# A change to a kernel

A Trainium2 kernel in Tile for eight cores. Each change is traced through the code before it is run; then its result is given, and at the end why.

## The inputs

From the reference program:

~~~python
D_MODEL = 1024
BATCH = 1
SEQ = 256
DEPTH = 1
CTX_LEN = 256
GRID_W = 64
D_RNN = 1024
RNN_HEADS = 4
RNN_HEAD_DIM = D_RNN // RNN_HEADS
CONV_W = 4
LRU_C = 8.0
D_POOL = 1024
POOL_WINDOWS = (2, 4, 8, 16)
POOL_GROUP = D_POOL // len(POOL_WINDOWS)
IN_COLS = 2 * D_RNN + D_POOL + 2 * D_MODEL
N_EXPERTS = 32
TOP_K = 4
D_FF = 1024
SWIGLU_LIMIT = 7.0
SWIGLU_ALPHA = 1.702
EPS = 1e-6
kernel_name = 'hybrid_rglru_pool_moe_block'
_drawn_inputs = setup_float32
def setup_float32(seed: int = 0) -> dict:
    key = jax.random.key(0)
    ks = iter(jax.random.split(key, 40))
    f32 = jnp.float32
    L = DEPTH
    def nrm(shape, scale):
        return jax.random.normal(next(ks), shape, f32) * scale
    def gain(shape):
        return 1.0 + 0.05 * jax.random.normal(next(ks), shape, f32)
    u = jax.random.uniform(next(ks), (L, 2, D_RNN), f32, minval=0.9, maxval=0.999)
    a0 = u ** (1.0 / LRU_C)
    lam = jnp.log(a0) - jnp.log1p(-a0)
    return {
        'x': nrm((BATCH, SEQ, D_MODEL), 1.0),
        'c': nrm((BATCH, D_MODEL), 1.0),
        'ctx': nrm((BATCH, CTX_LEN, D_MODEL), 1.0),
        'c_ctx': nrm((D_MODEL,), 1.0),
        'w_mod': nrm((L, D_MODEL, 6 * D_MODEL), 0.5 * D_MODEL ** -0.5),
        'b_mod': nrm((L, 6 * D_MODEL), 0.02),
        'norm_pre_mix': gain((L, D_MODEL)),
        'norm_post_mix': gain((L, D_MODEL)),
        'norm_pre_ffn': gain((L, D_MODEL)),
        'norm_post_ffn': gain((L, D_MODEL)),
        'w_in': nrm((L, D_MODEL, IN_COLS), D_MODEL ** -0.5),
        'conv_w': nrm((L, CONV_W, D_RNN), CONV_W ** -0.5),
        'conv_b': nrm((L, D_RNN), 0.02),
        'lru_wa': nrm((L, 2, RNN_HEADS, RNN_HEAD_DIM, RNN_HEAD_DIM), RNN_HEAD_DIM ** -0.5),
        'lru_ba': nrm((L, 2, D_RNN), 0.02),
        'lru_wx': nrm((L, 2, RNN_HEADS, RNN_HEAD_DIM, RNN_HEAD_DIM), RNN_HEAD_DIM ** -0.5),
        'lru_bx': nrm((L, 2, D_RNN), 0.02),
        'lru_lambda': lam,
        'pool_w': nrm((L, len(POOL_WINDOWS), POOL_GROUP, POOL_GROUP), POOL_GROUP ** -0.5),
        'pool_scale': 1.0 + 0.1 * jax.random.normal(next(ks), (L, D_POOL), f32),
        'w_rnn_proj': nrm((L, D_RNN, D_MODEL), D_RNN ** -0.5),
        'w_pool_proj': nrm((L, D_POOL, D_MODEL), D_POOL ** -0.5),
        'w_out': nrm((L, D_MODEL, D_MODEL), D_MODEL ** -0.5),
        'router_w': nrm((L, D_MODEL, N_EXPERTS), D_MODEL ** -0.5),
        'router_b': nrm((L, N_EXPERTS), 0.01),
        'exp_w1': nrm((L, N_EXPERTS, D_MODEL, 2 * D_FF), D_MODEL ** -0.5),
        'exp_b1': nrm((L, N_EXPERTS, 2 * D_FF), 0.02),
        'exp_w2': nrm((L, N_EXPERTS, D_FF, D_MODEL), D_FF ** -0.5),
        'exp_b2': nrm((L, N_EXPERTS, D_MODEL), 0.02),
    }
def setup_float32(seed=0):
    import zlib
    import numpy as np
    out = dict(_drawn_inputs(seed))
    spreads = {}
    factors = {'norm_post_ffn': 4.13, 'lru_ba': 8.0, 'lru_bx': 8.0, 'exp_b1': 8.0, 'exp_b2': 8.0}
    for name, (base, spread) in spreads.items():
        noise = np.random.default_rng([zlib.crc32(name.encode()), seed]).standard_normal(out[name].shape)
        drawn = base * np.exp(spread * noise) if base else spread * noise
        out[name] = __import__('jax').numpy.asarray(drawn.astype(out[name].dtype))
    for name, factor in factors.items():
        out[name] = (out[name] * factor).astype(out[name].dtype)
    return out
def setup_inputs():
    return {k: jnp.asarray(v).astype(jnp.bfloat16) for k, v in setup_float32(0).items()}
~~~

## The kernel

This version passes the check below.

~~~python
import math
import concourse.bass as bass
import concourse.tile as tile
from concourse import mybir
F32 = mybir.dt.float32
BF = mybir.dt.bfloat16
ALU = mybir.AluOpType
ACT = mybir.ActivationFunctionType
ALL8 = (("core_a", "core_b", "hbm"))
PAIR = ("core_a", "core_b")
GROUPS = [list(range(8))]
C = 256
EPS = 1e-6
NW2 = 5
def input_shard_spec():
    return {
        "conv_w": (None, None, PAIR),
        "conv_b": (None, PAIR),
        "lru_wa": (None, None, PAIR, None, "hbm"),
        "lru_wx": (None, None, PAIR, None, "hbm"),
        "lru_ba": (None, None, ALL8),
        "lru_bx": (None, None, ALL8),
        "lru_lambda": (None, None, ALL8),
        "pool_w": (None, PAIR, None, "hbm"),
        "pool_scale": (None, ALL8),
        "w_rnn_proj": (None, None, ALL8),
        "w_pool_proj": (None, None, ALL8),
        "exp_w1": (None, ALL8, None, None),
        "exp_b1": (None, ALL8, None),
        "exp_w2": (None, ALL8, None, None),
        "exp_b2": (None, ALL8, None),
    }
def kernel(tc, ins, outs):
    import contextlib
    with contextlib.ExitStack() as st:
        _body(tc, ins, outs, st)
def _body(tc, ins, outs, st):
    nc = tc.nc
    V, S, G, T, SP = nc.vector, nc.scalar, nc.gpsimd, nc.tensor, nc.sync
    out = outs[0]
    pid_sp = nc.sync.partition_id()
    pid_v = nc.vector.partition_id()
    ET = mybir.EngineType
    st.enter_context(tc.manual_schedule(engines={ET.PE, ET.Activation, ET.DVE, ET.Pool, ET.SP}))
    pool = st.enter_context(tc.tile_pool(name="sb", bufs=1))
    wpool = st.enter_context(tc.tile_pool(name="wexp", bufs=8))
    pp = st.enter_context(tc.tile_pool(name="pp", bufs=8, space=bass.MemoryType.PSUM))
    def ps(shape, dt=F32):
        t = pp.tile([128, 512] if dt == F32 else [128, 1024], dt, tag="ps", name="ps")
        n = 1
        for s in shape[1:]:
            n *= s
        ap = t[: shape[0], :n]
        if len(shape) == 3:
            ap = ap.rearrange("p (a b) -> p a b", a=shape[1])
        elif len(shape) == 4:
            ap = ap.rearrange("p (a b c) -> p a b c", a=shape[1], b=shape[2])
        return ap
    phase_cm = tc.tile_pool(name="phA", bufs=1)
    phase = [phase_cm.__enter__()]
    def keep(name, shape, dt=F32):
        return pool.tile(shape, dt, name=name)
    def sb(name, shape, dt=F32, tag=None):
        return phase[0].tile(shape, dt, name=name, tag=tag or name)
    def ts(e, o, i, s1, s2=None, op0=ALU.mult, op1=None):
        if op1 is None:
            return e.tensor_scalar(out=o, in0=i, scalar1=s1, scalar2=None, op0=op0)
        return e.tensor_scalar(out=o, in0=i, scalar1=s1, scalar2=s2, op0=op0, op1=op1)
    def stt(o, i, s, j, op0, op1, accum=None, e=None):
        return (e or V).scalar_tensor_tensor(out=o, in0=i, scalar=s, in1=j, op0=op0, op1=op1, accum_out=accum)
    def tt(e, o, a, b, op):
        return e.tensor_tensor(out=o, in0=a, in1=b, op=op)
    def A(o, i, f, **kw):
        return S.activation(o, i, f, **kw)
    def bc(ap, n):
        return ap.unsqueeze(2).to_broadcast([ap.shape[0], ap.shape[1], n])
    def warm(n):
        p = ps([128, 512])
        for _ in range(n):
            T.matmul(p, onesb[:], wsrc[:], start=True, stop=True)
    def rows_of(src, dst):
        for c in range(4):
            V.tensor_copy(xz[:, 0, 2 * c:2 * c + 2, 32 * c:32 * c + 32], src[:, 2 * c:2 * c + 2])
        for c in range(4):
            tt(V, xz[:, 1, 2 * c:2 * c + 2, 32 * c:32 * c + 32], src[:, 2 * c:2 * c + 2],
               xz[:, 0, 2 * c:2 * c + 2, 32 * c:32 * c + 32], ALU.subtract)
        p = ps([128, 2, 128])
        for z in range(2):
            for c in range(4):
                for w in range(2):
                    T.matmul(p[:, z], xz[:, w, 2 * c + z], idb[:], start=c == 0 and w == 0, stop=c == 3 and w == 1)
        S.copy(dst[:], p.rearrange("p a b -> p (a b)"))
    xt = [sb("xt%d" % i, [128, 1024], BF) for i in range(4)]
    def load_x(i):
        src = ins["ctx"] if i < 2 else ins["x"]
        SP.dma_start(out=xt[i][:], in_=src[0, (i % 2) * 128:(i % 2) * 128 + 128, :])
    load_x(0)
    cvec = keep("cvec", [16, 128], BF)
    SP.dma_start(out=cvec[0:8, :], in_=ins["c"][0, :].rearrange("(k p) -> k p", p=128))
    SP.dma_start(out=cvec[8:16, :], in_=ins["c_ctx"][:].rearrange("(k p) -> k p", p=128))
    for i in range(1, 4):
        load_x(i)
    wm = ins["w_mod"][0].rearrange("(k p) n -> p k n", p=128)
    wmA = sb("wmA", [128, 8, 256], BF)
    SP.dma_start(out=wmA[:], in_=wm[:, :, bass.ds(pid_sp * 256, 256)])
    vec1 = keep("vec1", [56, 128], BF)
    vec2 = keep("vec2", [12, 128], BF)
    vec3 = keep("vec3", [5, 128], BF)
    vec4 = keep("vec4", [24, 128], BF)
    VR = {}
    def load_vec(nm, ap, n):
        v = 0 if nm in ("b_mod", "n_prem") else 3 if nm.startswith("n_") else 2 if nm in ("ba", "bx", "pscale") else 1
        row = sum(m for w, _, m in VR.values() if w == v)
        SP.dma_start(out=(vec1, vec2, vec3, vec4)[v][row:row + n, :], in_=ap)
        VR[nm] = (v, row, n)
    load_vec("b_mod", ins["b_mod"][0].rearrange("(k p) -> k p", p=128), 48)
    wi = ins["w_in"][0].rearrange("(k p) n -> p k n", p=128)
    pair = pid_sp // 2
    w_xr = sb("w_xr", [128, 8, 256], BF)
    SP.dma_start(out=w_xr[:], in_=wi[:, :, bass.ds(pair * 256, 256)])
    load_vec("n_prem", ins["norm_pre_mix"][0].rearrange("(k p) -> k p", p=128), 8)
    w_g = sb("w_g", [128, 3, 8, 128], BF)
    SP.dma_start(out=w_g[:, 0], in_=wi[:, :, bass.ds(pid_sp * 128 + 1024, 128)])
    load_vec("conv_w", ins["conv_w"][0].rearrange("a (k p) -> (a k) p", p=128), 8)
    w_lru = sb("w_lru", [128, 2, 2, 2, 128], BF)
    SP.dma_start(out=w_lru[:, 0], in_=ins["lru_wa"][0, :, 0].rearrange("d (j p) n -> p d j n", p=128))
    load_vec("lam", ins["lru_lambda"][0], 2)
    SP.dma_start(out=w_lru[:, 1], in_=ins["lru_wx"][0, :, 0].rearrange("d (j p) n -> p d j n", p=128))
    load_vec("conv_b", ins["conv_b"][0].rearrange("(k p) -> k p", p=128), 2)
    SP.dma_start(out=w_g[:, 1], in_=wi[:, :, bass.ds(pid_sp * 128 + 3072, 128)])
    load_vec("ba", ins["lru_ba"][0], 2)
    SP.dma_start(out=w_g[:, 2], in_=wi[:, :, bass.ds(pid_sp * 128 + 4096, 128)])
    load_vec("bx", ins["lru_bx"][0], 2)
    w_xp = sb("w_xp", [128, 8, 256], BF)
    SP.dma_start(out=w_xp[:], in_=wi[:, :, bass.ds(pair * 256 + 2048, 256)])
    load_vec("pscale", ins["pool_scale"][:, :], 1)
    w_grp = sb("w_grp", [128, 2, 128], BF)
    SP.dma_start(out=w_grp[:], in_=ins["pool_w"][0, 0].rearrange("(p j) n -> p j n", p=128))
    wmB = sb("wmB", [128, 8, 512], BF)
    for h in range(2):
        SP.dma_start(out=wmB[:, 4 * h:4 * h + 4], in_=wm[:, 4 * h:4 * h + 4, bass.ds(pid_sp * 512 + 2048, 512)])
    load_vec("n_postm", ins["norm_post_mix"][0].rearrange("(k p) -> k p", p=128), 8)
    w_pr = sb("w_pr", [128, 2, 8, 128], BF)
    SP.dma_start(out=w_pr[:, 1], in_=ins["w_pool_proj"][0].rearrange("(p k) n -> p k n", p=128))
    load_vec("n_pref", ins["norm_pre_ffn"][0].rearrange("(k p) -> k p", p=128), 8)
    SP.dma_start(out=w_pr[:, 0], in_=ins["w_rnn_proj"][0].rearrange("(p k) n -> p k n", p=128))
    load_vec("n_postf", ins["norm_post_ffn"][0].rearrange("(k p) -> k p", p=128), 8)
    xor = keep("xor", [32, 1024], BF)
    w_r = keep("w_r", [128, 8, 32], BF)
    b_r = keep("b_r", [1, 32], BF)
    w_o = sb("w_o", [128, 1024], BF)
    b1r = keep("b1r", [128, 128], BF)
    b2t = keep("b2t", [4, 1024], BF)
    SMALL = [(w_o[:], ins["w_out"][0, bass.ds(pid_sp * 128, 128), :]),
             (w_r[:], ins["router_w"][0].rearrange("(k p) n -> p k n", p=128)),
             (xor[0:16, :], ins["x"][0, bass.ds(pid_sp * 16, 16), :]),
             (xor[16:32, :], ins["x"][0, bass.ds(pid_sp * 16 + 128, 16), :]),
             (b_r[:], ins["router_b"][:, :]),
             (b1r[0:64, :], ins["exp_b1"][0].rearrange("e (k p) -> (e k) p", p=128)),
             (b2t[:], ins["exp_b2"][0])]
    SEQ = [("1", 0, q) for q in range(4)]
    for e in range(1, 4):
        SEQ += [("1", e, 0), ("1", e, 1), ("2", e - 1, 0), ("1", e, 2), ("2", e - 1, 1), ("1", e, 3)]
    SEQ[-2:] = [("1", 3, 3), ("2", 2, 1), ("2", 3, 0), ("2", 3, 1)]
    wt = {}
    last = []
    wpools = [wpool]
    state = {"next": 0, "used": 0}
    def load(dst, src, depth):
        ins_ = SP.dma_start(out=dst, in_=src)
        if len(last) >= depth:
            tc.add_manual_dep(ins_.ins, last[-depth].ins.name,
                              mybir.DependencyInfo(mybir.DependencyClass.Sync, mybir.DependencyReason.DATA), reason="queue depth")
        last.append(ins_)
        if SMALL:
            dst, src = SMALL.pop(0)
            SP.dma_start(out=dst, in_=src)
    def load_next(depth):
        i = state["next"]
        state["next"] += 1
        layer, e, q = SEQ[i]
        src_pool = wpools[0 if i % (8 + NW2) < 8 else 1]
        if layer == "1":
            t = src_pool.tile([128, 2, 8, 256], BF, tag="we", name="we")
            w1e = ins["exp_w1"][0, e].rearrange("(k p) n -> p k n", p=128)
            for g in range(2):
                for h in range(2):
                    load(t[:, g, 4 * h:4 * h + 4], w1e[:, 4 * h:4 * h + 4, g * 1024 + q * 256:g * 1024 + q * 256 + 256], depth)
        else:
            t = src_pool.tile([128, 8, 512], BF, tag="we", name="we")
            w2e = ins["exp_w2"][0, e].rearrange("(k p) n -> p k n", p=128)
            if (e, q) == (3, 1):
                t = t[:].rearrange("p k (c n) -> p (k c n)", c=2).rearrange("p (c k n) -> p c k n", c=2, k=8)
                for c in range(2):
                    for h in range(2):
                        load(t[:, c, 4 * h:4 * h + 4], w2e[:, 4 * h:4 * h + 4, 512 + 256 * c:768 + 256 * c], depth)
            else:
                for h in range(4):
                    load(t[:, 2 * h:2 * h + 2], w2e[:, 2 * h:2 * h + 2, q * 512:(q + 1) * 512], depth)
        wt[SEQ[i]] = t
    def used(n):
        state["used"] += n
        while state["next"] < min(24, state["used"] + 8 + NW2):
            load_next(8)
    for i in range(8):
        load_next(4)
    modA = keep("modA", [128, 8, 4])
    modB = keep("modB", [128, 8, 4])
    ypa = keep("ypa", [128, 8, 256], BF)
    yra = keep("yra", [128, 8, 256], BF)
    mo = keep("mo", [128, 8, 256], BF)
    vt = keep("vt", [128, 2, 1088], BF)
    ccm = tc.collective(replica_groups=GROUPS, shared_outs=[t[:] for t in (modA, modB, ypa, yra, mo, vt)], sems=6)
    cc = ccm.__enter__()
    def gather(k, dst, src, **kw):
        n = cc.remote_dma_broadcast_einops(dst, src, remote_sem=cc.sems[k], **kw)
        cc.wait_inc(cc.sems[k], n, acquire=[dst])
    S.preload_act_table_set("exp_and_others")
    idf = keep("idf", [128, 128])
    G.memset(idf[:], 0.0)
    G.affine_select(out=idf[:], in_=idf[:], compare_op=ALU.not_equal, fill=1.0, base=0,
                    pattern=[[-1, 128]], channel_multiplier=1)
    dpq = sb("dpq", [128, 128])
    G.iota(dpq[:], pattern=[[-1, 128]], base=0, channel_multiplier=1, allow_small_or_imprecise_dtypes=True)
    ql = sb("ql", [128, 2, 64])
    G.iota(ql[:], pattern=[[0, 2], [1, 64]], base=0, channel_multiplier=0, allow_small_or_imprecise_dtypes=True)
    idb = keep("idb", [128, 128], BF)
    G.tensor_copy(idb[:], idf[:])
    blk = sb("blk", [128, 2, 64])
    G.memset(blk[:], 1.0)
    G.affine_select(out=blk[:], in_=blk[:], compare_op=ALU.is_ge, fill=0.0, base=0,
                    pattern=[[-64, 2], [0, 64]], channel_multiplier=1)
    G.affine_select(out=blk[:], in_=blk[:], compare_op=ALU.is_ge, fill=0.0, base=63,
                    pattern=[[64, 2], [0, 64]], channel_multiplier=-1)
    pick = keep("pick", [128, 64], BF)
    G.memset(pick[:], 0.0)
    G.tensor_copy(pick[0:64, :], idf[0:64, 0:64])
    G.memset(pick[64:65, :], 1.0)
    xpad = sb("xpad", [128, 2, 2, 260], BF)
    G.memset(xpad[:], 0.0)
    tri = keep("tri", [128, 128], BF)
    G.memset(tri[:], 1.0)
    G.affine_select(out=tri[:], in_=tri[:], compare_op=ALU.is_gt, fill=0.0, base=0,
                    pattern=[[1, 128]], channel_multiplier=-1)
    iot = keep("iot", [128, C], BF)
    G.iota(iot[:], pattern=[[1, C]], base=0, channel_multiplier=0, allow_small_or_imprecise_dtypes=True)
    wtab = sb("wtab", [128, 4])
    for g in range(4):
        V.memset(wtab[:, g:g + 1], float(1 << g))
    epst = keep("epst", [128, 2])
    V.memset(epst[:, 0:1], EPS)
    V.memset(epst[:, 1:2], 4 * EPS)
    onesb = keep("onesb", [128, 128], BF)
    V.memset(onesb[:], 1.0)
    wsrc = keep("wsrc", [128, 512], BF)
    V.memset(wsrc[:], 0.0)
    V.memset(b1r[64:128, :], 0.0)
    V.memset(b1r[64:65, :], 1.0)
    onesf = keep("onesf", [1, 32])
    V.memset(onesf[:], 1.0)
    hw = sb("hw", [128, 1])
    V.tensor_copy(hw[:], wtab[:, bass.ds(pid_v // 2, 1)])
    cs = sb("cs", [16, 128])
    A(cs[:], cvec[:], ACT.Tanh, scale=0.5)
    S.preload_act_table_set("natural_log_exp_and_others")
    pm1 = sb("pm1", [128, 128])
    pm2 = sb("pm2", [128, 128])
    pmi = sb("pmi", [128, 128])
    blk_f = blk[:].rearrange("p a b -> p (a b)")
    ql_f = ql[:].rearrange("p a b -> p (a b)")
    pmh = sb("pmh", [128, 128], BF)
    pml = sb("pml", [128, 128], BF)
    def pool_matrix():
        tt(V, pm1[:], pm1[:], blk_f, ALU.mult)
        ts(V, pm2[:], ql_f, hw[:], 64.0, ALU.add, ALU.min)
        ts(V, pmi[:], ql_f, hw[:], 0.0, ALU.subtract, ALU.max)
        tt(V, pm2[:], pm2[:], pmi[:], ALU.subtract)
        V.reciprocal(pmi[:], pm2[:])
        tt(V, pm1[:], pm1[:], pmi[:], ALU.mult)
        tt(V, pm1[:], pm1[:], idf[:], ALU.subtract)
        V.tensor_copy(pmh[:], pm1[:])
        tt(V, pml[:], pm1[:], pmh[:], ALU.subtract)
    ts(V, pm1[:], dpq[:], hw[:], 0.0, ALU.add, ALU.is_ge)
    ts(V, pm2[:], dpq[:], hw[:], 0.0, ALU.subtract, ALU.is_lt)
    stt(cs[:], cs[:], 1.0, cvec[:], ALU.add, ALU.mult)
    tt(V, pm1[:], pm1[:], pm2[:], ALU.mult)
    warm(7)
    p = ps([128, 16])
    T.transpose(p, cs[:], idf[0:16, 0:16])
    cT = sb("cT", [128, 8, 2, 2], BF)
    csf = sb("csf", [128, 2, 8])
    ts(V, csf[:], p.rearrange("p (a k) -> p a k", a=2), 0.5)
    cs2 = csf[:].rearrange("p a k -> p k a")
    V.tensor_copy(cT[:, :, 0, :], cs2)
    tt(V, cT[:, :, 1, :], cs2, cT[:, :, 0, :], ALU.subtract)
    ssq = sb("ssq", [128, 4])
    junk = sb("junk", [128, 1024], BF)
    junk2 = sb("junk2", [128, 1024], BF)
    for i in range(4):
        if i % 2 == 0:
            A(junk[:], xt[i][:], ACT.Square, accum_out=ssq[:, i:i + 1])
        else:
            stt(junk2[:], xt[i][:], 1.0, xt[i][:], ALU.mult, ALU.mult, accum=ssq[:, i:i + 1])
    rs0 = sb("rs0", [128, 4])
    A(rs0[:], ssq[:], ACT.Ln, scale=1.0 / 1024, bias=epst[:, 0:1])
    A(rs0[:], rs0[:], ACT.Exp, scale=-0.5)
    warm(6)
    p = ps([128, 2, 2, 2])
    for j in range(2):
        for k in range(8):
            T.matmul(p[:, j].rearrange("p a b -> p (a b)"), wmA[:, k, j * 128:(j + 1) * 128],
                     cT[:, k].rearrange("p a b -> p (a b)"), start=k == 0, stop=k == 7)
    mA = sb("mA", [128, 2, 2])
    mAh = sb("mAh", [128, 2, 2])
    V.tensor_copy(mAh[:], p[:, :, 0, :])
    tt(V, mA[:], mAh[:], p[:, :, 1, :], ALU.add)
    warm(3)
    xn = []
    for i in range(4):
        t = sb("xn%d" % i, [128, 1024], BF)
        ts(V, t[:], xt[i][:], rs0[:, i:i + 1])
        xn.append(t)
    gather(0, modA[:], mA[:].rearrange("p a b -> p (a b)"), repeat="R p f -> S p R f")
    groups = ((0, 1), (2, 3), (4, 5), (6,), (7,))
    pus = {}
    for grp in groups:
        p = ps([128, len(grp), 4, 128], BF)
        for z, k in enumerate(grp):
            for i in range(4):
                T.transpose(p[:, z, i], xn[i][:, k * 128:(k + 1) * 128], idb[:])
            pus[k] = p[:, z]
        if grp[0] == 2:
            p = ps([128, 56], BF)
            T.transpose(p, vec1[:], idb[0:56, 0:56])
            par1 = keep("par1", [128, 56])
            V.tensor_copy(par1[:], p)
    p = ps([128, 12], BF)
    T.transpose(p, vec2[:], idb[0:12, 0:12])
    par2 = keep("par2", [128, 12])
    par3 = keep("par3", [128, 5])
    par4 = keep("par4", [128, 24])
    pars = (par1, par2, par3, par4)
    def PV(nm, i=None):
        v, r, n = VR[nm]
        return pars[v][:, r:r + n] if i is None else pars[v][:, r + i:r + i + 1]
    mAf = sb("mAf", [128, 16, 2])
    gA = sb("gA", [128, 8, 2])
    tt(V, mAf[:], modA[:].rearrange("p r (j b) -> p (r j) b", j=2), bc(PV("b_mod")[:, 0:16], 2), ALU.add)
    stt(gA[:], mAf[:, 8:16, :], 1.0, bc(PV("n_prem"), 2), ALU.add, ALU.mult)
    uT = sb("uT", [128, 8, 512], BF)
    pxr = [ps([128, 2, 256]) for _ in range(2)]
    for k in (0, 2, 1, 4, 3, 5, 6, 7):
        for h, mi in ((0, 1), (1, 0)):
            src = pus[k][:, 2 * h:2 * h + 2].rearrange("p a b -> p (a b)")
            dst = uT[:, k, h * 256:(h + 1) * 256]
            if k in (2, 3, 6):
                A(dst, src, ACT.Identity, bias=mAf[:, k, mi:mi + 1], scale=gA[:, k, mi:mi + 1])
            else:
                ts(V, dst, src, gA[:, k, mi:mi + 1], mAf[:, k, mi:mi + 1], ALU.mult, ALU.add)
    for n, k in enumerate((0, 2, 1, 4, 3, 5, 6, 7)):
        for j in range(2):
            T.matmul(pxr[j].rearrange("p a b -> p (a b)"), w_xr[:, k, j * 128:(j + 1) * 128], uT[:, k], start=n == 0, stop=n == 7)
    V.tensor_copy(par2[:], p)
    pool_matrix()
    kneg = sb("kneg", [128, 2])
    kpos = sb("kpos", [128, 2])
    t1 = sb("t1", [128, 2])
    t2 = sb("t2", [128, 2])
    A(t1[:], PV("lam"), ACT.Abs)
    A(t1[:], t1[:], ACT.Exp, scale=-1.0)
    A(t1[:], t1[:], ACT.Ln, bias=1.0)
    S.preload_act_table_set("exp_and_others")
    hb = sb("hb", [128, 4])
    dg = sb("dg", [128, 4, 2, 128], BF)
    for j in range(2):
        for i in range(4):
            ts(G, dg[:, i, j], idf[:], PV("conv_w", 2 * i + j), 1.0, ALU.mult, ALU.mult)
    V.tensor_copy(xpad[:, 0, :, 2:258], pxr[0])
    S.copy(xpad[:, 1, :, 2:258], pxr[1])
    ts(V, t2[:], PV("lam"), -1.0, 0.0, ALU.mult, ALU.max)
    tt(V, t1[:], t1[:], t2[:], ALU.add)
    ts(V, kneg[:], t1[:], -4.0)
    ts(V, kpos[:], t1[:], 4.0)
    p = ps([128, 5], BF)
    T.transpose(p, vec3[:], idb[0:5, 0:5])
    V.tensor_copy(par3[:], p)
    ts(V, hb[:, 0:2], PV("ba"), 0.5)
    ts(V, hb[:, 2:4], PV("bx"), 0.5)
    ul = uT[:, :, 256:512]
    def gate_mm(q):
        p = ps([128, 256])
        for k in range(8):
            T.matmul(p, w_g[:, q, k], ul[:, k], start=k == 0, stop=k == 7)
        return p
    pg = gate_mm(0)
    gh = sb("gh", [128, 256])
    S.copy(gh[:], pg)
    xc = sb("xc", [128, 2, 512], BF)
    for j in range(2):
        p = ps([128, 2, 256])
        for i in range(4):
            T.matmul(p, dg[:, i, j], xpad[:, j, :, i:i + 256], start=i == 0, stop=i == 3)
        pf = p.rearrange("p a b -> p (a b)")
        if j == 0:
            ts(V, xc[:, j], pf, PV("conv_b", j), None, ALU.add)
        else:
            A(xc[:, j], pf, ACT.Identity, bias=PV("conv_b", j))
    g2 = sb("g2", [128, 256])
    tt(G, g2[:], gh[:], gh[:], ALU.mult)
    ts(G, g2[:], g2[:], 0.044715, 1.0, ALU.mult, ALU.add)
    tt(G, g2[:], g2[:], gh[:], ALU.mult)
    ts(G, gh[:], gh[:], 0.5, 0.0, ALU.mult, ALU.add)
    eye16 = keep("eye16", [128, 16], BF)
    G.memset(eye16[:], 0.0)
    for r in range(8):
        G.affine_select(out=eye16[:], in_=eye16[:], compare_op=ALU.not_equal, fill=1.0,
                        base=-16 * r, pattern=[[-1, 16]], channel_multiplier=1)
    selz = keep("selz", [128, 2, 4, 128], BF)
    G.memset(selz[:], 0.0)
    same32 = keep("same32", [128, 128])
    G.memset(same32[:], 0.0)
    for b in range(-3, 4):
        G.affine_select(out=same32[:], in_=same32[:], compare_op=ALU.not_equal, fill=1.0,
                        base=32 * b, pattern=[[-1, 128]], channel_multiplier=1)
    for i in range(2):
        for c in range(4):
            G.tensor_copy(selz[:, i, c, 32 * c + 16 * i:32 * c + 16 * i + 16], eye16[:])
    xz = keep("xz", [128, 2, 8, 128], BF)
    G.memset(xz[:], 0.0)
    xo = sb("xo", [128, 512], BF)
    V.tensor_copy(xo[:], xc[:, bass.ds(pid_v % 2, 1), :].rearrange("p a b -> p (a b)"))
    gt3 = []
    def sig_gate(q):
        p = gate_mm(q)
        sg = sb("sg%d" % q, [128, 256])
        A(sg[:], p, ACT.Tanh, scale=0.5)
        gt3.append(sg)
    ga, gi, aa, a2, th = [], [], [], [], []
    def lru_mm(q, dr):
        gt = sb("ga%d" % dr, [128, 512], F32, tag="xt%d" % dr) if q == 0 else sb("gi%d" % dr, [128, 512], BF)
        p = ps([128, 512])
        for j in range(2):
            T.matmul(p, w_lru[:, q, dr, j], xc[:, j], start=j == 0, stop=j == 1)
        A(gt[:], p, ACT.Tanh, scale=0.5, bias=hb[:, 2 * q + dr:2 * q + dr + 1])
        (ga, gi)[q].append(gt)
    lru_mm(0, 0)
    lru_mm(0, 1)
    for dr in range(2):
        t = sb("aa%d" % dr, [128, 512], F32, tag="xt%d" % (2 + dr))
        A(t[:], ga[dr][:], ACT.Exp, scale=kneg[:, dr:dr + 1], bias=kneg[:, dr:dr + 1])
        aa.append(t)
        t = sb("th%d" % dr, [128, 512], F32, tag="xn%d" % dr)
        A(t[:], ga[dr][:], ACT.Tanh, scale=kpos[:, dr:dr + 1], bias=kpos[:, dr:dr + 1])
        th.append(t)
        t = sb("a2%d" % dr, [128, 512], F32, tag="xn%d" % (2 + dr))
        tt(V, t[:], aa[dr][:], aa[dr][:], ALU.mult)
        stt(t[:], t[:], 1.0, th[dr][:], ALU.add, ALU.mult)
        a2.append(t)
    for dr in range(2):
        lru_mm(1, dr)
        stt(gi[dr][:], gi[dr][:], 1.0, xo[:], ALU.add, ALU.mult)
    S.preload_act_table_set("sqrt_and_others")
    for dr in range(2):
        A(a2[dr][:], a2[dr][:], ACT.Sqrt, scale=0.25)
    S.preload_act_table_set("exp_and_others")
    A(g2[:], g2[:], ACT.Tanh, scale=0.7978845608028654)
    sig_gate(1)
    sig_gate(2)
    xpt = sb("xpt", [128, 2, 256], BF)
    pxp = ps([128, 2, 256])
    for i in range(2):
        for k in range(8):
            T.matmul(pxp[:, i], uT[:, k, 256 + i * 128:384 + i * 128], w_xp[:, k], start=k == 0, stop=k == 7)
    V.tensor_copy(xpt[:], pxp)
    pB = ps([128, 4, 2])
    for j in range(4):
        for k in range(8):
            T.matmul(pB[:, j], wmB[:, k, j * 128:(j + 1) * 128], cT[:, k, :, 0], start=k == 0, stop=k == 7)
    mB = sb("mB", [128, 4])
    mBh = sb("mBh", [128, 4])
    V.tensor_copy(mBh[:], pB[:, :, 0])
    tt(V, mB[:], mBh[:], pB[:, :, 1], ALU.add)
    gather(1, modB[:], mB[:], repeat="R p f -> S p R f")
    hst = []
    for dr in range(2):
        if dr:
            stt(gh[:], g2[:], 1.0, gh[:], ALU.add, ALU.mult)
        b_ = sb("bb%d" % dr, [128, 512], F32, tag="xt%d" % dr)
        tt(V, b_[:], a2[dr][:], gi[dr][:], ALU.mult)
        hs = sb("hs%d" % dr, [128, 512], F32, tag="xn%d" % dr)
        if dr == 0:
            V.tensor_tensor_scan(hs[:], aa[dr][:], b_[:], 0.0, ALU.mult, ALU.add)
        else:
            V.tensor_tensor_scan(hs[:, 0:256][:, ::-1], aa[dr][:, 0:256][:, ::-1], b_[:, 0:256][:, ::-1], 0.0, ALU.mult, ALU.add)
            V.tensor_tensor_scan(hs[:, 256:512][:, ::-1], aa[dr][:, 256:512][:, ::-1], b_[:, 256:512][:, ::-1], hs[:, 0:1], ALU.mult, ALU.add)
        hst.append(hs)
    yp = sb("yp", [128, 256], BF)
    dT = sb("dT", [128, 2, 256], BF)
    p = ps([128, 2, 256])
    for j in range(2):
        for i in range(2):
            o = p[:, j, i * 128:(i + 1) * 128]
            T.matmul(o, xpt[:, i, j:256:2], pmh[:], start=True, stop=False)
            T.matmul(o, xpt[:, i, j:256:2], pml[:], start=False, stop=True)
    S.copy(dT[:], p)
    p = ps([128, 256])
    for j in range(2):
        T.matmul(p, w_grp[:, j], dT[:, j], start=j == 0, stop=j == 1)
    A(yp[:], p, ACT.Copy, scale=PV("pscale"))
    gather(2, ypa[:], yp[:], repeat="R (a k) f -> S (R a) k f", sizes={"k": 8})
    S.preload_act_table_set("natural_log_exp_and_others")
    yr = sb("yr", [128, 256], BF)
    hsum = sb("hsum", [128, 256])
    tt(V, hsum[:], hst[0][:, 256:512], hst[1][:, 256:512], ALU.add)
    tt(V, yr[:], hsum[:], gh[:], ALU.mult)
    gather(3, yra[:], yr[:], repeat="R (a k) f -> S (R a) k f", sizes={"k": 8})
    warm(8)
    p = ps([128, 24], BF)
    T.transpose(p, vec4[:], idb[0:24, 0:24])
    V.tensor_copy(par4[:], p)
    mBf = keep("mBf", [128, 32])
    tt(V, mBf[:], modB[:].rearrange("p r j -> p (r j)"), PV("b_mod")[:, 16:48], ALU.add)
    g1c, sh2c, sc2c, g2c = (mBf[:, 8 * q:8 * q + 8] for q in range(4))
    G1 = keep("G1", [128, 8])
    tt(V, G1[:], g1c, PV("n_postm"), ALU.mult)
    G2 = keep("G2", [128, 8])
    stt(G2[:], sc2c, 1.0, PV("n_pref"), ALU.add, ALU.mult)
    G3 = keep("G3", [128, 8])
    tt(V, G3[:], g2c, PV("n_postf"), ALU.mult)
    G3b = sb("G3b", [128, 8, 32])
    V.tensor_copy(G3b[:], bc(G3[:], 32))
    wrf = keep("wrf", [128, 8, 32])
    wrs = keep("wrs", [128, 8, 32])
    V.tensor_copy(wrf[:], w_r[:])
    tt(V, wrs[:], wrf[:], bc(G2[:], 32), ALU.mult)
    brf = keep("brf", [1, 32])
    V.tensor_copy(brf[:], b_r[:])
    shb = sb("shb", [128, 8, 32])
    V.tensor_copy(shb[:], bc(sh2c, 32))
    p = ps([32, 32])
    for k in range(8):
        T.matmul(p, shb[:, k], wrf[:, k], start=k == 0, stop=False)
    T.matmul(p, onesf[:], brf[:], start=False, stop=True)
    loff = keep("loff", [32, 32])
    S.copy(loff[:], p)
    xoT = keep("xoT", [128, 8, 32])
    p = ps([128, 8, 32], BF)
    for k in range(8):
        T.transpose(p[:, k], xor[:, k * 128:(k + 1) * 128], idb[0:32, 0:32])
    S.copy(xoT[:], p)
    b1g = keep("b1g", [128, 4, 8])
    p = ps([128, 4, 16], BF)
    T.transpose(p.rearrange("p a b -> p (a b)"), b1r[0:64, :], idb[0:64, 0:64])
    ts(V, b1g[:], p[:, :, 0:8], 1.702)
    mg = sb("mg", [128, 256], BF)
    mt = []
    for q, yy in ((1, ypa), (0, yra)):
        p = ps([128, 256])
        for r in range(8):
            T.matmul(p, w_pr[:, q, r], yy[:, r], start=r == 0, stop=r == 7)
        m_ = sb("mt%d" % q, [128, 256])
        stt(m_[:], gt3[q][:], 1.0, p, ALU.add, ALU.mult)
        mt.append(m_)
    tt(V, mg[:], mt[0][:], mt[1][:], ALU.add)
    v3 = "p (i s q) -> p i s q"
    ms = sb("ms", [128, 8, 8, 2, 16], BF)
    for b in range(4):
        p = ps([128, 2, 256])
        for z in range(2):
            T.matmul(p[:, z], w_o[:, (2 * b + z) * 128:(2 * b + z + 1) * 128], mg[:], start=True, stop=True)
        for z in range(2):
            dst = ms[:, :, 2 * b + z].rearrange("p s i q -> p i s q")
            src = p[:, z].rearrange(v3, i=2, s=8)
            if b % 2 == 0:
                V.tensor_copy(dst, src)
            else:
                S.copy(dst, src)
    gather(4, mo[:], ms[:].rearrange("p s k i q -> p s (k i q)"), rearrange="R p S f -> S p R f")
    G3r = keep("G3r", [128, 256])
    rows_of(G3b, G3r)
    phase_cm.__exit__(None, None, None)
    wpools.append(st.enter_context(tc.tile_pool(name="wexp2", bufs=NW2, reuse_waits="tile")))
    phase[0] = st.enter_context(tc.tile_pool(name="phB", bufs=1, reuse_waits="tile"))
    for i in range(8, 8 + NW2):
        load_next(4)
    warm(6)
    x1T = keep("x1T", [128, 8, 32])
    gls = []
    for q in range(3):
        gls.append([sb("%s%d" % (nm, q), [128, C]) for nm in ("gl", "thm", "ln")[1:]])
        G.memset(gls[q][0][:], 0.0)
        G.memset(gls[q][1][:], 0.0)
    actT = [sb("actT%d" % q, [128, 8, C], BF) for q in range(2)]
    yTs = [sb("yT%d" % q, [128, 4, C], BF) for q in range(2)]
    ysb = [sb("ysb%d" % t, [128, 1024], BF) for t in range(2)]
    G.memset(ysb[1][:], 0.0)
    for q in range(2):
        G.memset(yTs[q][:], 0.0)
    pm = ps([128, 8, 32])
    for r in range(8):
        T.matmul(pm.rearrange("p a b -> p (a b)"), idb[:], mo[:, r], start=r == 0, stop=r == 7)
    sq1 = sb("sq1", [128, 8, 32], BF)
    A(sq1[:], pm, ACT.Square)
    p = ps([128, 32])
    for k in range(8):
        T.matmul(p, onesb[:], sq1[:, k], start=k == 0, stop=k == 7)
    warm(5)
    mgn = sb("mgn", [128, 8, 32])
    tt(V, mgn[:], pm, bc(G1[:], 32), ALU.mult)
    rs1 = sb("rs1", [128, 32])
    A(rs1[:], p, ACT.Ln, scale=1.0 / 1024, bias=epst[:, 1:2])
    A(rs1[:], rs1[:], ACT.Exp, scale=-0.5)
    tt(V, mgn[:], mgn[:], rs1[:].unsqueeze(1).to_broadcast([128, 8, 32]), ALU.mult)
    tt(V, x1T[:], mgn[:], xoT[:], ALU.add)
    sq2 = sb("sq2", [128, 8, 32], BF)
    A(sq2[:], x1T[:], ACT.Square)
    x1b = sb("x1b", [128, 8, 32], BF)
    V.tensor_copy(x1b[:], x1T[:])
    p2 = ps([32, 1])
    for k in range(8):
        T.matmul(p2, sq2[:, k], onesb[:, 0:1], start=k == 0, stop=k == 7)
    pl = ps([32, 32])
    for k in range(8):
        T.matmul(pl, x1T[:, k], wrs[:, k], start=k == 0, stop=k == 7)
    pv = [ps([32, 4, 128], BF) for _ in range(2)]
    for k in range(8):
        T.transpose(pv[k // 4][:, k % 4], x1b[:, k], idb[:])
    rs2 = sb("rs2", [32, 1])
    A(rs2[:], p2, ACT.Ln, scale=1.0 / 1024, bias=epst[0:32, 0:1])
    A(rs2[:], rs2[:], ACT.Exp, scale=-0.5)
    snd = sb("snd", [32, 1088], BF)
    pvf = [t.rearrange("p a b -> p (a b)") for t in pv]
    lg = sb("lg", [32, 32])
    stt(lg[:], pl, rs2[:], loff[:], ALU.mult, ALU.add)
    top8 = sb("top8", [32, 8])
    V.max(out=top8[:], in_=lg[:])
    ngm = sb("ngm", [32, 1])
    ts(V, ngm[:], top8[:, 0:1], -1.0)
    ex = sb("ex", [32, 32])
    A(ex[:], lg[:], ACT.Exp, bias=ngm[:])
    A(snd[:, 512:1024], pvf[1], ACT.Copy, scale=rs2[:])
    ts(V, snd[:, 0:512], pvf[0], rs2[:])
    exm = sb("exm", [32, 32])
    den = sb("den", [32, 1])
    stt(exm[:], lg[:], top8[:, 3:4], ex[:], ALU.is_ge, ALU.mult, accum=den[:])
    V.reciprocal(den[:], den[:])
    ts(V, snd[:, 1024:1056], exm[:], den[:])
    stt(snd[:, 1056:1088], exm[:], den[:], snd[:, 1024:1056], ALU.mult, ALU.subtract)
    gather(5, vt[:], snd[:], repeat="R (i q) f -> S (R q) i f", sizes={"i": 2})
    ccm.__exit__(None, None, None)
    S.preload_act_table_set("silu_and_others")
    x1r = sb("x1r", [128, 256])
    rows_of(x1T, x1r)
    warm(3)
    PIECES = ((0, 512), (512, 256), (768, 256))
    fr = [sb("fr%d" % j, [128, 2, n], BF) for j, (_, n) in enumerate(PIECES)]
    oall = sb("oall", [128, 2, 1024], BF)
    ccm = tc.collective(replica_groups=GROUPS, shared_outs=[t[:] for t in fr + [oall]], sems=7)
    cc2 = ccm.__enter__()
    def gather2(k, dst, src, **kw):
        n = cc2.remote_dma_broadcast_einops(dst, src, remote_sem=cc2.sems[k], **kw)
        cc2.wait_inc(cc2.sems[k], n, acquire=[dst])
    wloc = sb("wloc", [128, 2, 4])
    V.tensor_copy(wloc[:], vt[:, :, bass.ds(pid_v * 4 + 1024, 4)])
    mloc = sb("mloc", [128, 2, 4], BF)
    ts(V, mloc[:], wloc[:], 0.0, None, ALU.is_gt)
    pcn = ps([1, 4])
    for i in range(2):
        T.matmul(pcn, onesb[:, 0:1], mloc[:, i], start=i == 0, stop=i == 1)
    p = ps([128, 2, 4])
    T.matmul(p[:, 0], tri[:], mloc[:, 0], start=True, stop=True)
    T.matmul(p[:, 1], tri[:], mloc[:, 1], start=True, stop=False)
    T.matmul(p[:, 1], onesb[:], mloc[:, 0], start=False, stop=True)
    warm(3)
    slot = sb("slot", [128, 2, 4])
    ts(V, slot[:], mloc[:], -4096.0, 4096.0, ALU.mult, ALU.add)
    I32 = mybir.dt.int32
    cnti = sb("cnti", [1, 8], I32)
    ts(V, cnti[:, 0:4], pcn, 4.0, float(C), ALU.add, ALU.min)
    V.tensor_scalar(out=cnti[:, 0:4], in0=cnti[:, 0:4], scalar1=0x1FC, scalar2=None, op0=ALU.bitwise_and)
    tt(V, slot[:], slot[:], p, ALU.add)
    why = "the counts are clamped where they are computed"
    shp = {}
    KINDS = {0: [], 20: [], 4: [(C, 2)], 8: [], 12: [(128, 4)], 16: [(128, 2)]}
    def load_shapes(eng, engine, cols, kinds):
        _, vals = nc.values_load_multi_w_load_instructions(
            cnti[0:1, cols], engines=[engine], min_val=1, max_val=512, skip_runtime_bounds_check_because=why)
        es = [c % 4 for c in range(cols.start, cols.stop)]
        for kind in kinds:
            for e in es:
                shp[eng, kind + e] = eng.shape_register(kind + e)
            eng.move_shape([shp[eng, kind + e] for e in es], [[(0 if kind == 20 else 1, v)] + KINDS[kind] for v in vals])
    load_shapes(T, ET.PE, slice(0, 1), [0, 20])
    load_shapes(S, ET.Activation, slice(0, 1), [0])
    def dyn(ap, eng, j):
        return ap.shape_from_register(shp[eng, j])
    sel = sb("sel", [128, 2, 4, C], BF)
    def select(e):
        for i in range(2):
            ts(V if e < 2 else G, sel[:, i, e], iot[:], slot[:, i, e:e + 1], None, ALU.is_equal)
    select(0)
    ovf = sb("ovf", [1, 4])
    ts(V, ovf[:], pcn, 128.0, 127.0, ALU.is_gt, ALU.mult)
    ts(V, cnti[:, 4:8], ovf[:], 1.0, None, ALU.add)
    load_shapes(V, ET.DVE, slice(0, 1), [0])
    selws = [sb("selw%d" % q, [128, 2, C], BF) for q in range(2)]
    def combine_select(e):
        for i in range(2):
            ts(G, selws[e % 2][:, i], iot[:], slot[:, i, e:e + 1], whalf[:, i, e:e + 1], ALU.is_equal, ALU.mult)
    vgs = {}
    def dispatch(e, bs):
        if e not in vgs:
            vgs[e] = sb("vg", [128, 8, C], BF, tag="vg%d" % (e % 2))
        vg = vgs[e]
        for b in bs:
            p = ps([128, 2, C])
            for z in range(2):
                k = 2 * b + z
                for i in range(2):
                    T.matmul(dyn(p[:, z], T, e), vt[:, i, k * 128:(k + 1) * 128], dyn(sel[:, i, e], T, e), start=i == 0, stop=i == 1)
            for z in range(2):
                k = 2 * b + z
                if b % 2 == 0:
                    ts(V, dyn(vg[:, k], V, e), dyn(p[:, z], V, e), G2[:, k:k + 1], sh2c[:, k:k + 1], ALU.mult, ALU.add)
                else:
                    A(dyn(vg[:, k], S, e), dyn(p[:, z], S, e), ACT.Identity, bias=sh2c[:, k:k + 1], scale=G2[:, k:k + 1])
    dispatch(0, range(4))
    warm(4)
    select(1)
    wlo = sb("wlo", [128, 2, 4])
    V.tensor_copy(wlo[:], vt[:, :, bass.ds(pid_v * 4 + 1056, 4)])
    tt(V, wloc[:], wloc[:], wlo[:], ALU.add)
    whalf = sb("whalf", [128, 2, 4])
    ts(V, whalf[:], wloc[:], 1.0 / 1.702)
    pf4 = [[ps([128, 512]) for _ in range(2)] for _ in range(2)]
    pcT = sb("pcT", [128, 4, 2, 256], BF)
    combT = sb("combT", [4, 256], BF)
    def combine_matrix(e):
        p = ps([128, 2, 2, 128], BF)
        for t in range(2):
            for i in range(2):
                T.transpose(p[:, t, i], selws[e % 2][:, i, t * 128:(t + 1) * 128], idb[:])
        S.copy(pcT[:, e], p.rearrange("p t i b -> p t (i b)"))
    def combine_weights():
        p = ps([4, 2, 128])
        for i in range(2):
            T.transpose(p[:, i], wloc[:, i], idf[:])
        S.copy(combT[:], p.rearrange("p a b -> p (a b)"))
    def combine_start():
        for i in range(2):
            for h in range(2):
                T.matmul(pf4[i][h], combT[:, i * 128:(i + 1) * 128], b2t[:, 512 * h:512 * h + 512], start=True, stop=False, skip_group_check=True)
    acts = {}
    TOP = 11.914 / (1.0 + math.exp(-11.914))
    def layer1(e, q):
        acts[e] = actT[e % 2]
        w = wt["1", e, q]
        for z in range(2):
            u = 2 * q + z
            pz = ps([128, 2, C])
            for g in range(2):
                o = dyn(pz[:, g], T, e)
                for k in range(8):
                    T.matmul(o, w[:, g, k, z * 128:(z + 1) * 128], dyn(vgs[e][:, k], T, e), start=k == 0, stop=k == 7 and g == 0)
                if g:
                    T.matmul(o, b1r[:], pick[:, 16 * e + 8 + u:16 * e + 9 + u].to_broadcast([128, C]).shape_from_register(shp[T, 20 + e]), start=False, stop=True)
            thm, ln = gls[u % 3]
            A(dyn(thm[:], S, e), dyn(pz[:, 0], S, e), ACT.Silu, scale=1.702, bias=b1g[:, e, u:u + 1])
            ts(V, dyn(ln[:], V, e), dyn(pz[:, 1], V, e), -6.0, 8.0, ALU.max, ALU.min)
            pending.append((e, u))
            if len(pending) > 1:
                finish1()
        used(1)
    pending = []
    def finish1():
        e, u = pending.pop(0)
        thm, ln = gls[u % 3]
        stt(acts[e][:, u], thm[:], TOP, ln[:], ALU.min, ALU.mult)
    def w2cols(e, c):
        w = wt["2", e, c // 512]
        if (e, c // 512) == (3, 1):
            return w[:, c // 256 - 2, :, c % 256:c % 256 + 128]
        return w[:, :, c % 512:c % 512 + 128]
    def layer2_t(e, c0, n):
        for c in range(c0, c0 + n, 256):
            p = ps([128, 2, C])
            for z in range(2):
                w = w2cols(e, c + 128 * z)
                for k in range(8):
                    T.matmul(dyn(p[:, z], T, e), w[:, k], dyn(acts[e][:, k], T, e), start=k == 0, stop=k == 7)
            b = c % 512 // 128
            V.tensor_copy(dyn(yTs[c0 // 512][:, b:b + 2], V, 4 + e), dyn(p, V, 4 + e))
        if (c0 + n) % 512 == 0:
            used(1)
    def blocks(ap, n):
        return ap.rearrange("p (a b) -> p a b", a=n // 128)
    def layer2_rows(e, c0, n):
        r = 12 + e if n == 512 else 16 + e
        for t in range(2):
            p = ps([128, n // 128, 128], BF)
            for z in range(n // 128):
                o, src = p[:, z], yTs[c0 // 512][:, c0 % 512 // 128 + z, 128 * t:128 * t + 128]
                if t:
                    T.matmul(dyn(o, T, 8 + e), src, dyn(idb[:], T, 8 + e), is_transpose=True)
                else:
                    T.transpose(o, src, idb[:])
            dst = ysb[t][:, c0:c0 + n]
            if t:
                S.activation(dyn(blocks(dst, n), S, r), dyn(p, S, r), ACT.Copy)
            else:
                S.copy(dst, p.rearrange("p a b -> p (a b)"))
    def combine(e, c0, n):
        h = c0 // 512
        r = 12 + e if n == 512 else 16 + e
        for i in range(2):
            toks = slice(128 * i, 128 * i + 128)
            dst = pf4[i][h][:, c0 % 512:c0 % 512 + n]
            T.matmul(dst, pcT[:, e, 0, toks], ysb[0][:, c0:c0 + n], start=False, stop=False, skip_group_check=True)
            T.matmul(dyn(blocks(dst, n), T, r), pcT[:, e, 1, toks], dyn(blocks(ysb[1][:, c0:c0 + n], n), T, r),
                     start=False, stop=e == 3, skip_group_check=True)
    def send(j):
        c0, n = PIECES[j]
        fT = sb("fT%d" % j, [128, 2, n], BF)
        for i in range(2):
            src = pf4[i][c0 // 512][:, c0 % 512:c0 % 512 + n]
            if i == 0:
                V.tensor_copy(fT[:, i], src)
            else:
                S.copy(fT[:, i], src)
        gather2(j, fr[j][:].rearrange("p i f -> p (i f)"), fT[:].rearrange("p i f -> p (i f)"), rearrange="R (S q) f -> S (R q) f")
    combine_select(0)
    select(2)
    for q in range(4):
        layer1(0, q)
        if q == 0:
            for eng, engine in ((T, ET.PE), (S, ET.Activation), (V, ET.DVE)):
                load_shapes(eng, engine, slice(1, 4), [0, 20] if eng is T else [0])
        if q == 1:
            dispatch(1, (0, 1))
        if q == 2:
            dispatch(1, (2, 3))
            combine_weights()
            load_shapes(V, ET.DVE, slice(0, 4), [4])
            load_shapes(T, ET.PE, slice(4, 8), [8, 12])
            load_shapes(S, ET.Activation, slice(4, 8), [12])
    combine_start()
    for e in range(1, 4):
        layer1(e, 0)
        layer1(e, 1)
        layer2_t(e - 1, 0, 512)
        combine_matrix(e - 1)
        combine_select(e)
        if e == 1:
            select(3)
        layer1(e, 2)
        layer2_rows(e - 1, 0, 512)
        if e < 3:
            layer2_t(e - 1, 512, 512)
            combine(e - 1, 0, 512)
            dispatch(e + 1, (0, 1))
            layer1(e, 3)
            layer2_rows(e - 1, 512, 512)
            dispatch(e + 1, (2, 3))
            combine(e - 1, 512, 512)
        else:
            load_shapes(T, ET.PE, slice(7, 8), [16])
            load_shapes(S, ET.Activation, slice(7, 8), [16])
            combine(2, 0, 512)
            layer1(3, 3)
            combine_matrix(3)
            warm(2)
            layer2_t(2, 512, 512)
            layer2_rows(2, 512, 512)
            warm(2)
            combine(2, 512, 512)
    while pending:
        finish1()
    S.preload_act_table_set("natural_log_exp_and_others")
    warm(3)
    layer2_t(3, 0, 512)
    layer2_rows(3, 0, 512)
    layer2_t(3, 512, 256)
    combine(3, 0, 512)
    send(0)
    layer2_rows(3, 512, 256)
    layer2_t(3, 768, 256)
    combine(3, 512, 256)
    send(1)
    layer2_rows(3, 768, 256)
    combine(3, 768, 256)
    send(2)
    warm(2)
    pF = ps([128, 256])
    for c in range(4):
        j = max(c - 1, 0)
        for i in range(2):
            T.matmul(pF, selz[:, i, c], fr[j][:, i, 256 * c - PIECES[j][0]:256 * c - PIECES[j][0] + 256],
                     start=c == 0 and i == 0, stop=c == 3 and i == 1)
    junk = sb("junkf", [128, 256], BF)
    ss = sb("ss", [128, 1])
    A(junk[:], pF, ACT.Square, accum_out=ss[:])
    p = ps([128, 1])
    T.matmul(p, same32[:], ss[:], start=True, stop=True)
    fo = sb("fo", [128, 256])
    tt(V, fo[:], pF, G3r[:], ALU.mult)
    rs3 = sb("rs3", [128, 1])
    A(rs3[:], p, ACT.Ln, scale=1.0 / 1024, bias=epst[:, 0:1])
    A(rs3[:], rs3[:], ACT.Exp, scale=-0.5)
    oT = sb("oT", [128, 256], BF)
    stt(oT[:], fo[:], rs3[:], x1r[:], ALU.mult, ALU.add)
    for c in range(4):
        gather2(3 + c, oall[:, :, 256 * c:256 * c + 256], oT[32 * c:32 * c + 32, :], repeat="R (i q) f -> S (R q) i f", sizes={"i": 2})
    ccm.__exit__(None, None, None)
    for c in range(4):
        SP.dma_start(out=out[0].rearrange("(i p) d -> p i d", p=128)[:, :, 256 * c:256 * c + 256], in_=oall[:, :, 256 * c:256 * c + 256])
~~~

## The check

Each version is built for the chip and then run in the instruction-level simulator with its race detector on. The run must end, and the outputs must be finite and agree with the reference within bounds. A version can fail by a data race, a semaphore race, a deadlock, NaN or inf, wrong values, a read of memory that it has not written, or a refusal by the build. The simulator fills memory that was never written with NaN and refuses most reads of bytes that still belong to an earlier tile. Tile gives a tile its slot at its first write; tiles of one tag take their slots in the order in which the code first writes them, while other ready work may be reordered; a deadlock over slots is found when the kernel is built.

## Change 1, to the kernel above

~~~diff
--- before.py
+++ after.py
@@ -2,6 +2,7 @@
 import concourse.bass as bass
 import concourse.tile as tile
 from concourse import mybir
+from concourse.replica_groups import get_cc_xor_peer_info
 F32 = mybir.dt.float32
 BF = mybir.dt.bfloat16
 ALU = mybir.AluOpType
@@ -594,6 +595,8 @@
     yTs = [sb("yT%d" % q, [128, 4, C], BF) for q in range(2)]
     ysb = [sb("ysb%d" % t, [128, 1024], BF) for t in range(2)]
     G.memset(ysb[1][:], 0.0)
+    oall = sb("oall", [128, 8, 256], BF)
+    G.memset(oall[:], 0.0)
     for q in range(2):
         G.memset(yTs[q][:], 0.0)
     pm = ps([128, 8, 32])
@@ -654,8 +657,7 @@
     warm(3)
     PIECES = ((0, 512), (512, 256), (768, 256))
     fr = [sb("fr%d" % j, [128, 2, n], BF) for j, (_, n) in enumerate(PIECES)]
-    oall = sb("oall", [128, 2, 1024], BF)
-    ccm = tc.collective(replica_groups=GROUPS, shared_outs=[t[:] for t in fr + [oall]], sems=7)
+    ccm = tc.collective(replica_groups=GROUPS, shared_outs=[t[:] for t in fr + [oall]], sems=4)
     cc2 = ccm.__enter__()
     def gather2(k, dst, src, **kw):
         n = cc2.remote_dma_broadcast_einops(dst, src, remote_sem=cc2.sems[k], **kw)
@@ -871,12 +873,11 @@
             warm(2)
             layer2_t(2, 512, 512)
             layer2_rows(2, 512, 512)
-            warm(2)
+            warm(3)
             combine(2, 512, 512)
     while pending:
         finish1()
     S.preload_act_table_set("natural_log_exp_and_others")
-    warm(3)
     layer2_t(3, 0, 512)
     layer2_rows(3, 0, 512)
     layer2_t(3, 512, 256)
@@ -908,8 +909,16 @@
     A(rs3[:], rs3[:], ACT.Exp, scale=-0.5)
     oT = sb("oT", [128, 256], BF)
     stt(oT[:], fo[:], rs3[:], x1r[:], ALU.mult, ALU.add)
+    for arm in tc.SwitchCoreId([ET.Pool], n=128):
+        rank = arm.logical % 8
+        to = get_cc_xor_peer_info(arm.logical, rank)
+        cc2.remote_dma(oall[:, rank], oT[:], remote_sem=cc2.sems[3], pid=to.peer_pid, routing_id=to.peer_routing_id,
+                       dma_engine_mask=to.peer_dma_mask)
+        if rank == 0:
+            n = sum(get_cc_xor_peer_info(arm.logical + r, r).peer_dma_mask.bit_count() for r in range(8))
+            cc2.wait_inc(cc2.sems[3], n, acquire=[oall[:]])
+    ccm.__exit__(None, None, None)
+    o5 = out[0].rearrange("(i r q) (c n) -> c i q r n", i=2, r=8, c=4)
     for c in range(4):
-        gather2(3 + c, oall[:, :, 256 * c:256 * c + 256], oT[32 * c:32 * c + 32, :], repeat="R (i q) f -> S (R q) i f", sizes={"i": 2})
-    ccm.__exit__(None, None, None)
-    for c in range(4):
-        SP.dma_start(out=out[0].rearrange("(i p) d -> p i d", p=128)[:, :, 256 * c:256 * c + 256], in_=oall[:, :, 256 * c:256 * c + 256])
+        for i in range(2):
+            SP.dma_start(out=o5[c, i], in_=oall[32 * c + 16 * i:32 * c + 16 * i + 16])
~~~

### Trace

1. Hunks in order.
 - An import of `get_cc_xor_peer_info`.
 - `oall` becomes `[128, 8, 256]` BF, is allocated in `phB` earlier, and is zeroed by `G.memset`.
 - The later `oall` tile goes; the second collective has 4 semaphores instead of 7.
 - `warm(2)` becomes `warm(3)` before `combine(2, 512, 512)`, and the `warm(3)` after the Silu table switch goes. Both touch tag `ps`.
 - Four final broadcasts on semaphores 3..6 become one `remote_dma` per core in a switch on Pool, on semaphore 3, with a wait in the rank 0 arms only.
 - Four output DMAs become eight, through `o5`.

2. Size and legality of `oall`. Old: 2*1024*2 = 4096 bytes per partition. New: 8*256*2 = 4096 bytes. `phB` does not grow. The memset is a GpSimd write to SBUF, bf16, which that engine may do. It stands beside `G.memset(ysb[1][:], 0.0)` and the `yTs` memsets.

3. Does the early memset meet bytes of `phA`? The pool is opened with `reuse_waits="tile"` after `phase_cm.__exit__`, so the first write waits for the old tiles on those bytes. All their accessors stand earlier in the code: the last are `gather(4, ...)`, which reads `ms`, and `rows_of(G3b, G3r)`. Pool has no later instruction that those accessors need, so the wait cannot close a cycle.

4. Can a peer's write reach core 0's `oall` before core 0's memset? `oall` is in `shared_outs` of the collective entered after the memset. Independently of how entry signals readiness, each core's `oT` depends on `pF`, which reads `fr`, acquired from all cores by `gather2(0..2)`. Core 0's own sends there are traced after its memset, and broadcasts go out after the collective is entered. The memset is on Pool ahead of the whole expert phase, and the tile dependency on `oall` orders it before the entry of the collective that shares it. The order holds.

5. Semaphores. `sems=4` gives indices 0..3. `send(0)`, `send(1)`, `send(2)` use 0, 1, 2 through `gather2(j, ...)`. The new code uses only `cc2.sems[3]`. No two transfers with separate waits share one. On ranks 1..7 semaphore 3 is neither incremented nor waited for. On rank 0 one wait takes the total of all eight senders, so no partial value is used as completion. The Trainium skill's DMA page says that an intermediate count does not tell which bytes landed; the single wait on the full sum respects that.

6. Who sends where? `rank = arm.logical % 8`, peer by xor with `rank`. First trip, logical 0: 0 xor 0 = 0, into `oall[:, 0]` of itself. Middle, logical 5: 5 xor 5 = 0, into `oall[:, 5]` of core 0. Last of the chip, 7 xor 7 = 0, `oall[:, 7]`. Logical 127: rank 7, 127 xor 7 = 120, the chip's rank 0. So eight writers fill eight disjoint column slots on rank 0. The count: for `arm.logical` = 0, r = 0..7, the call is `get_cc_xor_peer_info(0 + r, r)`, exactly the call that sender r makes. The summed `peer_dma_mask.bit_count()` matches the masks given to `dma_engine_mask`, provided each engaged engine posts one increment; the body of `remote_dma` is left out.

7. Does the read wait for data? `wait_inc(..., acquire=[oall[:]])` names the whole tile. The SP DMAs read `oall` after the switch and after `ccm.__exit__`, so on rank 0 they follow the acquire. On other ranks they follow the memset and read zeros, which are written bytes, so no NaN appears. Source `oT` is written by the DVE `stt` before the switch; the DMA reads it as a tracked tile.

8. Layout. `oT` has partition 32c + 16i + q, as the old slices `oT[32 * c:32 * c + 32, :]` with `"(i q)"` show. The old destination partition is 16R + q with `i` in the free dimension, so token = 128i + 16R + q, column 256c + n. The new `o5` splits tokens `(i r q)` with i=2, r=8, so q=16, and columns `(c n)` with n=256. `o5[c, i]` has shape [16, 8, 256]; `oall[32c+16i : +16]` has shape [16, 8, 256]. First: c=0, i=0, partitions 0..15, tokens 16r+q, columns 0..255. Middle: c=2, i=0, partitions 64..79, columns 512..767. Last: c=3, i=1, partitions 112..127, tokens 128+16r+q, columns 768..1023. Every element is written once. The SBUF side steps partitions in dim 0 only, as the Trainium skill's DMA rules require.

9. Warm-ups. `warm(n)` takes one `ps` tile whatever n is. After `combine_start` four of the eight banks belong to `pf4`. Changing 2 to 3 adds one matmul; dropping the later `warm(3)` drops one allocation with no reader. The next `ps` tiles in `layer2_t(3, 0, 512)` each have readers in order (`V.tensor_copy`), so a free slot still comes round. No value depends on a warm tile, and no wait that guards data went with it.

10. Removed waits: the four acquires of the old gathers, on every core. Is anything else dependent on them? Only the output DMAs read `oall`. On rank 0 the new acquire replaces them. On ranks 1..7 nothing replaces them, and none is needed against a race, since no peer writes there.

11. What do ranks 1..7 deliver? Their `out` becomes zeros in full. Is that wrong by the check? The kernel gives no output shard spec, and the printed text does not say whose copy is compared. If each core's copy counted, seven would be wrong; if the result is core 0's, it is complete. The zeroing memset makes those cores' reads defined, which fits a single returned copy, but does not prove it.

12. Weighing. No race, slot cycle, semaphore clash or layout fault follows from the printed lines. The riskiest new access is the read of `oall` on rank 0 by the output DMAs, closed by `cc2.wait_inc(cc2.sems[3], n, acquire=[oall[:]])`. The remaining risk is finite wrong values, should the zero copies of the other cores be compared, with the hidden increment count of `remote_dma` behind it. The forecast is that the version passes.

Verdict before the run: it passes the check (chance of passing: 66 in 100).

### Result

The version passed the check.

## Why change 1 passed

A near version read memory that it had not written, or went out of bounds:

~~~text
concourse.bass_interp.WorkerFailure: Worker process crashed during simulation: 2 (exit code 1), 3 (exit code 1), 4 (exit code 1), 5 (exit code 1), 6 (exit code 1), 7 (exit code 1), 8 (exit code 1)
Worker 2 raised RuntimeError: Attempt to read data for sbuf tensor oall_1031 (id: 172) accessed memory that's potentially conflicting with
- xc_480 (line 65, id: 90)
- g2_493 (line 65, id: 91)
- xo_559 (line 65, 
~~~

From that version to this one:

~~~diff
--- before.py
+++ after.py
@@ -596,4 +596,6 @@
     ysb = [sb("ysb%d" % t, [128, 1024], BF) for t in range(2)]
     G.memset(ysb[1][:], 0.0)
+    oall = sb("oall", [128, 8, 256], BF)
+    G.memset(oall[:], 0.0)
     for q in range(2):
         G.memset(yTs[q][:], 0.0)
@@ -656,5 +658,4 @@
     PIECES = ((0, 512), (512, 256), (768, 256))
     fr = [sb("fr%d" % j, [128, 2, n], BF) for j, (_, n) in enumerate(PIECES)]
-    oall = sb("oall", [128, 8, 256], BF)
     ccm = tc.collective(replica_groups=GROUPS, shared_outs=[t[:] for t in fr + [oall]], sems=4)
     cc2 = ccm.__enter__()
~~~

The weak place is the read of `oall` on the seven cores that receive nothing. Every arm pushes its `oT` to the xor peer `get_cc_xor_peer_info(arm.logical, rank)`, so `oall[:, rank]` is filled only on rank 0, yet all eight cores run `SP.dma_start(out=o5[c, i], in_=oall[...])`. `G.memset(oall[:], 0.0)` keeps that right: it is a local first write of all 8*256 columns, so it gives the tile its slot after the earlier owners and defines its bytes on every core.

The near version lacked that line. Its message lists workers 2 to 8 as failed, seven of eight, with the absent one likely rank 0. Worker 2's read of `oall` conflicted with `xc`, `g2` and `xo`, tiles of the first phase pool. The rule, that bytes of an earlier tile may not be read, comes from the stated check and the message.

On rank 0 the pushed data is guarded by `cc2.wait_inc(cc2.sems[3], n, acquire=[oall[:]])`, with `n` summed over eight senders. That call executes nothing; it makes the later reads of `oall` wait. The memset stands before the collective that shares `oall`, and every peer's `oT` needs `fr` pieces that rank 0 sends later, so no push precedes the zeroing.

On a chip. No chip run of this version is shown, and a pass in the simulator leaves that open.

The trace in hindsight. Step 7 decided it: on the other ranks the reads "follow the memset and read zeros, which are written bytes". Step 12 then named the rank 0 read as riskiest, while the near run broke on seven other workers.

Step 5 is false where it says that on ranks 1..7 semaphore 3 is "neither incremented nor waited for": the join pads the other arms up to the largest total, and a dependent after it waits for that total. Step 10 is false for the same reason in "On ranks 1..7 nothing replaces them". Step 1 misplaces the dropped `warm(3)`: it followed the preload of `natural_log_exp_and_others`, while the `warm(3)` after the `silu_and_others` preload stays; no value depends on either.

The pass settles step 11's doubt: zeros from the other ranks do not fail this check. Step 6's increment count rested on the left-out body of `remote_dma`, and the xor pairing on the helper's name; the pass supports both.

To carry over. When an all-core broadcast becomes a send to one core, check that every core which receives nothing and still reads the destination has a local write of it, and that this write, where it also runs on the receiving core, precedes the peers' pushes.
